# A change to a kernel

A Trainium2 kernel in raw Bass. Each change is traced through the code before it is run; then its result is given, and at the end why.

## The inputs

From the reference program:

~~~python
D_MODEL = 1024
BATCH = 1
SEQ = 512
DEPTH = 2
N_A_LAYERS = DEPTH // 2
N_B_LAYERS = DEPTH - N_A_LAYERS
D_SSM = D_MODEL
SSM_GROUP = 16
N_GROUPS = D_SSM // SSM_GROUP
STATE = 64
N_HEADS = 16
HEAD_DIM = 64
D_ATT = N_HEADS * HEAD_DIM
D_FF = 2816
CONV_W = 3
Q_BLOCK = 128
EPS = 1e-6
DT_MIN = 1e-3
DT_MAX = 1e-1
CTX_LEN = 256
GRID_W = 64
ROPE_BASE = 10000.0
GQA_HEADS = 8
GQA_KV_HEADS = 2
GQA_HEAD_DIM = 64
MLA_HEADS = 8
MLA_Q_RANK = 256
MLA_KV_RANK = 128
MLA_NOPE_DIM = 64
MLA_ROPE_DIM = 32
MLA_V_DIM = 64
ATTN_WIDTH = GQA_HEADS * GQA_HEAD_DIM + MLA_HEADS * MLA_V_DIM
ATTN_SPLITS = (GQA_HEADS * GQA_HEAD_DIM, GQA_KV_HEADS * GQA_HEAD_DIM, GQA_KV_HEADS * GQA_HEAD_DIM,
               MLA_Q_RANK, MLA_KV_RANK, MLA_ROPE_DIM, ATTN_WIDTH)
ATTN_IN = (GQA_HEADS + 2 * GQA_KV_HEADS) * GQA_HEAD_DIM + MLA_Q_RANK + MLA_KV_RANK + MLA_ROPE_DIM + ATTN_WIDTH
HY_WIDTH = D_MODEL
HY_ORDER = 2
HY_SHORT = 3
HY_BANDS = 16
HY_EMB = 1 + 2 * HY_BANDS
HY_FFN = 64
def setup_inputs(seed=0):
    out = dict(first_inputs(seed))
    for name, value in second_inputs(seed + 1).items():
        if name != "x":
            out[name + "_2"] = value
    return out
def setup_inputs(seed=0):
    import zlib
    import numpy as np
    out = dict(_drawn_inputs(seed))
    spreads = {}
    factors = {'norm_mix': 5.403,
     'norm_ffn': 2.794,
     'norm_kv': 5.363,
     'norm_final': 2.871,
     'ssm_a_re': 8.0,
     'ssm_b_re': 3.208,
     'ssm_b_im': 3.172,
     'ssm_c_re': 3.218,
     'ssm_c_im': 3.164,
     'ffn_conv_b': 8.0,
     'ctx_2': 3.129,
     'ada_b_2': 4.483,
     'norm_w_2': 4.952,
     'attn_q_norm_2': 8.0,
     'attn_k_norm_2': 8.0,
     'mla_q_norm_2': 8.0,
     'mla_kv_norm_2': 8.0,
     'hy_conv_b_2': 21.495,
     'hy_ffn_b1_2': 4.393,
     'hy_ffn_b2_2': 3.472,
     'hy_freq_2': 8.0}
    for name, (base, spread) in spreads.items():
        noise = np.random.default_rng([zlib.crc32(name.encode()), seed]).standard_normal(out[name].shape)
        drawn = base * np.exp(spread * noise) if base else spread * noise
        out[name] = __import__('jax').numpy.asarray(drawn.astype(out[name].dtype))
    for name, factor in factors.items():
        out[name] = (out[name] * factor).astype(out[name].dtype)
    return out
~~~

## The kernel

This version passes the check below. Parts that the changes do not touch are left out, as marked.

~~~python
from contextlib import ExitStack
import numpy as np
import concourse.bass as bass
from concourse import mybir
ALU = mybir.AluOpType
ACT = mybir.ActivationFunctionType
AX = mybir.AxisListType
F32 = mybir.dt.float32
P = 128
D = 1024
KT = D // P
L = 512
LC = 256
LA = LC + L
F = 2816
FT = F // P
# ... lines 17 to 23 left out
PANEL = 8 * 256
# ... lines 25 to 32 left out
COLS = {}
# ... lines 34 to 38 left out
    COLS[_name] = _n
    _n += _w
NCOLS = _n
MATS = {n: i for i, n in enumerate(("ident", "ones", "negtri", "negones", "blk", "rope", "ropem", "later"))}
def build(nc, A, out, dbg=None):
    ctx = ExitStack()
    with ctx:
# ... lines 46 to 49 left out
        X = sb("X", KT * L)[:, :].rearrange("p (k t) -> p k t", k=KT)
# ... lines 51 to 54 left out
        cols = sb("cols", NCOLS)
        sq = sb("sq", 4 * L)
        rms = sb("rms", L)
        scr = sb("scr", 4 * L)
        ada = sb("ada", 2 * 48)
        small = sb("small", 640)
        masks = ctx.enter_context(nc.sbuf_tensor("masks", [P, 2, P], mybir.dt.bfloat16))
        big = sb("big", 29760)
        psum = ctx.enter_context(nc.psum_tensor("psum", [P, 8, 512], F32))
        spec = nc.dram_tensor("spec", [2, 2, 2, P, 2048], F32, kind="Internal").ap()
        def mat(n):
            return mats[:, MATS[n] * P:(MATS[n] + 1) * P]
        def col(n, i=0, r=P):
            return cols[0:r, COLS[n] + i:COLS[n] + i + 1]
        bank_full = [sem(f"bank_full{b}") for b in range(8)]
        bank_free = [sem(f"bank_free{b}") for b in range(8)]
# ... lines 71 to 80 stand in the diff
        turn = [0]
        def take(pe, key, bank=None, n=1, release=None):
            if bank is None:
                bank = turn[0] % 8
                turn[0] += 1
            for r in {last_release[b] for b in range(bank, bank + n)} - {None}:
                pe.wait_ge(*r)
            filled[bank] += 1
            if release is None:
                freed[bank] += 1
                release = (bank_free[bank], freed[bank])
            for b in range(bank, bank + n):
                last_release[b] = release
            assert key not in tile, key
            tile[key] = (bank, filled[bank], release)
            return psum[:, bank:bank + n, :] if n > 1 else psum[:, bank, :]
        def ps(key, n=1):
            b = tile[key][0]
            return psum[:, b:b + n, :] if n > 1 else psum[:, b, :]
        def full(key):
            return bank_full[tile[key][0]], tile[key][1]
        def free(key):
            return tile[key][2]
        def fills(ins, key):
            ins.then_inc(bank_full[tile[key][0]], 1)
        def frees(ins, key):
            ins.then_inc(bank_free[tile[key][0]], 1)
        loads, occupant, loaded = [], [None] * SLOTS, [0] * SLOTS
        def panel(pe, src, kts, width=256):
            s = len(loads) % SLOTS
            loads.append([src, s, kts * width, occupant[s]])
            occupant[s] = None
            loaded[s] += 16
            pe.wait_ge(slot_full[s], loaded[s])
            return s, ring[:, s * PANEL:s * PANEL + kts * width].rearrange("p (k n) -> p k n", k=kts)
        def panel_done(s, after):
            occupant[s] = after
# ... lines 118 to 120 left out
        def bigv(at, w):
            return big[:, at:at + w]
# ... lines 123 to 137 left out
        A8 = sq[:, 1728:1856].rearrange("p (a r g) -> p a r g", a=2, r=2)
        CC = scr[:, 0:1024].rearrange("p (r g h) -> p r g h", r=2, g=GH)
        CT = scr[:, 1024:2048].rearrange("p (r g h) -> p r g h", r=2, g=GH)
        BRAW = bigv(P2, 1024).rearrange("p (r g h) -> p r g h", r=2, g=GH)
        BTMP = bigv(P2 + 1024, 1024).rearrange("p (r g h) -> p r g h", r=2, g=GH)
# ... lines 143 to 148 stand in the diff
        Q = bigv(12288, 4096).rearrange("p (k t) -> p k t", k=KT)
        O = bigv(16384, 4096).rearrange("p (k t) -> p k t", k=KT)
        ZW = 1280
# ... lines 152 to 171 left out
        Z0 = bigv(0, 4096).rearrange("p (k t) -> p k t", k=KT)
        Z1 = bigv(4096, 4096).rearrange("p (k t) -> p k t", k=KT)
        Z2 = bigv(8192, 4096).rearrange("p (k t) -> p k t", k=KT)
        ZT = Hb[:, :].rearrange("p (s n) -> p s n", s=4)
        YW = bigv(12288, 4096).rearrange("p (f a n) -> p f a n", f=2, a=4)
        DFT = bigv(16384, 4096)
        FWDC = DFT[:, 0:1024].rearrange("p (s k) -> p s k", s=4)
        FWDS = DFT[:, 1024:2048].rearrange("p (s k) -> p s k", s=4)
        INVC = DFT[:, 2048:3072].rearrange("p (f t) -> p f t", f=2)
        INVS = DFT[:, 3072:4096].rearrange("p (f t) -> p f t", f=2)
        SPEC = [bigv(20480 + 2048 * i, 2048) for i in range(2)]
        CS = bigv(24576, 2048).rearrange("p (a n) -> p a n", a=2)
        PD = bigv(26624, 2048)
        PO = scr[:, 0:2048]
        OCS = sq[:, 0:1024].rearrange("p (a n) -> p a n", a=2)
# ... lines 187 to 192 stand in the diff
        HID = sq[:, 0:1024].rearrange("p (a t) -> p a t", a=2)
        EMB = sq[:, 1024:1536]
        ARG = sq[:, 1536:2048]
        INVN = small[:, 600:616]
# ... lines 197 to 214 left out
        def _(pe):
# ... lines 216 to 230 left out
            def lin(name, w, nb, src, kts=KT, wait=None, n=L, ms=2, x_base=None):
                for p_ in range(nb):
                    s, wp = panel(pe, w[p_][:, :], kts)
# ... lines 234 to 247 left out
            for nb in range(4):
                s, wp = panel(pe, A["ssm_w_in"][nb][:, :], KT)
# ... lines 250 to 284 left out
            for t in range(8):
# ... lines 286 to 292 left out
                for r in range(2):
                    for g_ in range(4):
                        for gh in range(2):
                            c0 = (r * 4 + g_) * 64
# ... lines 297 to 300 left out
            for t in range(16):
                key = ("K", t)
                o = take(pe, key)
                if t == 0:
                    pe.wait_ge(S["ca_ready"], 1)
                for g_ in range(4):
                    g = 4 * t + g_
                    h0, gi = 64 * (g // GH), g % GH
                    for r, ca in enumerate((CAR, CAI)):
                        i = pe.matmul(o[0:16, g_ * P:(g_ + 1) * P], BB[h0:h0 + 64, r, gi, :],
# ... lines 311 to 330 stand in the diff
                o = take(pe, key)
                if t == 0:
                    pe.wait_ge(S["x_states"], 1)
# ... lines 334 to 357 left out
            lin("glu", A["ssm_w_glu"], 8, lambda k: YT[:, k, :], wait=yt_wait)
            def ffn(l):
                norm(f"ffn{l}")
                lin(f"up{l}", A[f"ffn_w_up{l}"], FT, lambda k: H[:, k, :], wait=h_wait)
                nh[0] += 8
                for nb in range(4):
                    keys = [(f"down{l}", 2 * nb + m) for m in range(2)]
                    os_ = [take(pe, k_, release=x_release(8 + 16 * l, k_[1])) for k_ in keys]
                    for kc in range(3):
                        kn = min(8, FT - 8 * kc)
                        s, wp = panel(pe, A[f"ffn_w_down{l}"][nb][:, kc * PANEL:kc * PANEL + kn * 256], kn)
                        for m in range(2):
                            for k in range(kn):
                                kk = 8 * kc + k
                                if nb == 0 and m == 0:
                                    pe.wait_ge(*free((f"up{l}", 2 * kk + 1)))
                                i = pe.matmul(os_[m], wp[:, k, m * P:(m + 1) * P], FA[:, kk, :], start=kk == 0,
                                              stop=kk == FT - 1)
                            if kc == 2:
# ... lines 377 to 385 stand in the diff
                for tp in range(2):
                    key = ("v", nb, tp)
                    o = take(pe, key)
                    for t_ in range(2):
                        for k in range(KT):
# ... lines 391 to 397 left out
            lin("q", A["attn_w_q"], 4, lambda k: H[:, k, :], wait=h_wait)
# ... lines 399 to 461 left out
            s, wp = panel(pe, A["in_kv"][0][:, :], KT)
# ... lines 463 to 479 left out
            s, wp = panel(pe, A["in_ckv"][0][:, :], KT, width=160)
# ... lines 481 to 497 left out
            s, wp = panel(pe, A["mla_w_uq"][0][:, :], 2, width=768)
# ... lines 499 to 505 left out
            s, wp = panel(pe, A["mla_w_ukv"][0][:, :], 1, width=1024)
# ... lines 507 to 527 left out
            def sm_scores(n):
# ... lines 529 to 538 left out
                for c in range(2):
                    ks = slice(c * 384, (c + 1) * 384)
# ... lines 541 to 579 left out
            lin("wo2", A["attn_w_out"], 4, lambda k: G2[:, k, :], wait=o2_wait, x_base=32)
            pe.wait_ge(S["hid_in"], 48)
# ... lines 582 to 584 left out
            pe.wait_ge(S["hid_ready"], 1)
            fills(pe.matmul(o[0:64, :], small[0:64, 64:128], HID[0:64, 0, :], start=True, stop=True), ("hid", 1))
            pe.wait_ge(S["hid_ready"], 2)
            pe.wait_ge(S["hid_one"], 1)
            pe.wait_ge(S["dft_in"], 16)
            for o_ in range(2):
                for hf in range(2):
                    u = 2 * o_ + hf
                    for d in range(2):
                        for t in range(4):
                            key = ("f", u, d, t)
                            o = take(pe, key)
                            c0 = (2 * o_ + d) * 1024 + hf * 512
                            fills(pe.matmul(o, HID[0:65, 1, t * P:(t + 1) * P], W3[0:65, c0:c0 + 512], start=True,
# ... lines 599 to 611 stand in the diff
                        for a, (tab, par) in enumerate(((FWDC, 0), (FWDC, 1), (FWDS, 0), (FWDS, 1))):
                            key = ("fs", u, f, a)
                            o = take(pe, key)
                            for t in range(2):
                                i = pe.matmul(o, tab[:, 2 * par + t, f * P:(f + 1) * P], FE[:, a // 2, 2 * par + t, :],
                                              start=t == 0, stop=t == 1)
                            fills(i, key)
            norm("nw1")
            for w in ("z0", "z1", "z2", "zg"):
# ... lines 621 to 664 stand in the diff
            norm("final2")
        @block.sync
        def _(sp):
            def put(dst, src, s):
                sp.dma_start(dst, src).then_inc(S[s], 16)
# ... lines 670 to 675 left out
            for src, s, w, after in loads:
                if after is not None:
                    sp.wait_ge(*after)
                sp.dma_start(ring[:, s * PANEL:s * PANEL + w], src).then_inc(slot_full[s], 16)
            sp.wait_ge(S["out_done"], 8)
            put(out[:, :, :], X[:, :, :], "phase")
            sp.wait_ge(S["phase"], 16)
        @block.scalar
        def _(act):
            steps = [0]
            def step(i):
                i.then_inc(S["act_step"], 1)
                steps[0] += 1
            def own():
                act.wait_ge(S["act_step"], steps[0])
# ... lines 691 to 706 left out
            def evac(key, dst, src=None, func=ACT.Copy, **kw):
                act.wait_ge(*full(key))
                frees(act.activation(dst, ps(key) if src is None else src, func, **kw), key)
# ... lines 710 to 758 left out
            def ffn(l):
                norm(f"ffn{l}", ready=x_wait)
                n_x[0] += 8
                def silu(m):
                    act.wait_ge(*free((f"up{l}", 2 * m)))
                    if m >= 2:
                        act.wait_ge(*free((f"up{l}", 2 * (m - 2) + 1)))
                    act.activation(SILU[:, m % 2, :], CONVG[:, m % 2, :], ACT.Silu).then_inc(S["silu_ready"], 1)
                for m in range(FT):
                    if m >= 2:
                        act.wait_ge(S["silu_ready"], FT * l + m - 1)
                    act.wait_ge(*full((f"up{l}", 2 * m)))
                    act.activation(CONVG[:, m % 2, :], ps((f"up{l}", 2 * m)), ACT.Identity,
                                   bias=col(f"conv{l}", 3 * FT + m), scale=col(f"conv{l}", 2 * FT + m)) \
                        .then_inc(S["conv_base"], 1)
                    if m >= 1:
                        silu(m - 1)
                silu(FT - 1)
# ... lines 777 to 852 left out
            def sm_evac(n):
                h, qt = n // 4, n % 4
                if qt == 0 and h >= 1:
                    act.wait_ge(*(full(("o2", (h - 1) // 2)) if h % 2 == 0 else (S["pt_used"], (h - 1) // 2 + 1)))
# ... lines 857 to 863 left out
            for i in range(2):
                act.wait_ge(S["arg_ready"], 2 + i)
                act.activation(HID[0:64, i, :], ARG[0:64, :], ACT.Sin).then_inc(S["hid_ready"], 1)
            for u in range(4):
# ... lines 868 to 878 stand in the diff
            for w in range(3):
                for t in range(8):
                    act.wait_ge(*full((f"z{w}", t)))
                    act.activation((Z0, Z1, Z2)[w][:, t, :], ps((f"z{w}", t)), ACT.Identity,
                                   bias=col("hyb", 8 * w + t), scale=col("hyw", 24 + 8 * w + t)) \
                        .then_inc(S["conv_base"], 1)
            for t in range(8):
# ... lines 886 to 913 stand in the diff
            steps = [0]
            def step(i):
                i.then_inc(S["pool_step"], 1)
                steps[0] += 1
            def own():
                pool.wait_ge(S["pool_step"], steps[0])
            pool.wait_ge(S["ssm_in"], 48)
            pool.wait_ge(S["pw_ready"], 1)
# ... lines 922 to 936 left out
            pool.dma_start(scr[0:16, 0:64], A["ssm_d"][:, :]).then_inc(S["d_in"], 16)
            pool.sem_inc(S["ca_ready"], 1)
            pool.wait_ge(*full(("bt", 15)))
            pool.memset(bigv(P1, 8192), 0.0).then_inc(S["t_zero"], 1)
            pool.wait_ge(S["d_in"], 16)
            dg = CT[0:16, :, :, :].rearrange("p r g h -> p (r g) h")
            pool.tensor_tensor(dg, mat("ident")[0:16, 0:16].rearrange("p (a h) -> p a h", a=1).broadcast_to([16, G, GS]),
                               scr[0:16, 0:64].rearrange("p (g a) -> p g a", a=1).broadcast_to([16, G, GS]), ALU.mult) \
                .then_inc(S["k_diag"], 1)
            for t in range(16):
# ... lines 947 to 952 stand in the diff
            pool.wait_ge(S["x_ready"], 32)
            for m in range(8):
                pool.wait_ge(*full(("down1", m)))
            pool.dma_start(XC[:, :, :], A["ctx"][:, :, :]).then_inc(S["ctx_in"], 16)
            pool.dma_start(ROPE[:, :, :], A["rope"][:, :, :]).then_inc(S["rope_in"], 16)
# ... lines 958 to 968 left out
            pool.dma_start(small[0:64, 0:128], A["hy_w12"][:, :]).then_inc(S["hid_in"], 16)
            pool.dma_start(EMB[0:33, :], A["emb"][:, :]).then_inc(S["hid_in"], 16)
            pool.dma_start(W3[0:65, :], A["hy_w3"][:, :]).then_inc(S["hid_in"], 16)
            pool.dma_start(DFT[:, :], A["dft"][:, :]).then_inc(S["dft_in"], 16)
# ... lines 973 to 978 stand in the diff
                    pool.dma_start(spec[u // 2, u % 2, f], SPO[:, :]).then_inc(S["spec_out"], 16)
            pool.wait_ge(S["spec_out"], 128)
            pool.wait_ge(S["z_ready"], 8)
            for u in range(8):
                if u == 0:
                    pool.dma_start(SPEC[0], spec[0, 0, 0]).then_inc(S["spec_in0"], 16)
                if u < 7:
                    v = u + 1
                    if v >= 2:
                        pool.wait_ge(S["yw_dve"], v - 1)
                        pool.wait_ge(S["yw_pool"], v - 1)
                    pool.dma_start(SPEC[v % 2], spec[v // 4, (v // 2) % 2, v % 2]).then_inc(S[f"spec_in{v % 2}"], 16)
                C, Sn, Kr, Qi = CS[:, 0, :], CS[:, 1, :], SPEC[u % 2][:, 0:1024], SPEC[u % 2][:, 1024:2048]
                pool.wait_ge(S[f"spec_in{u % 2}"], 16 * (u // 2 + 1))
                pool.wait_ge(S["cs_ready"], 2 * (u + 1))
                pool.wait_ge(*free(("sp", u, 0)))
                pool.wait_ge(*free(("sp", u, 2)))
# ... lines 996 to 1008 left out
        def _(dve):
            steps = [0]
            def step(i):
                i.then_inc(S["dve_step"], 1)
                steps[0] += 1
            def own():
                dve.wait_ge(S["dve_step"], steps[0])
            TT, TS, STT = dve.tensor_tensor, dve.tensor_scalar, dve.scalar_tensor_tensor
# ... lines 1017 to 1042 left out
            dve.tensor_copy(masks[:, 0, :], mat("ident")).then_inc(S["masks_ready"], 1)
# ... lines 1044 to 1104 left out
            dve.sem_inc(S["pw_ready"], 1)
# ... lines 1106 to 1144 left out
            dve.sem_inc(S["ba_ready"], 1)
# ... lines 1146 to 1149 left out
            for c in range(1, NC_ - 1):
# ... lines 1151 to 1153 left out
                own()
                step(TT(RTMP[:, 0, :, :], RTMP[:, 0, :, :], RTMP[:, 1, :, :], ALU.add))
                own()
# ... lines 1157 to 1176 stand in the diff
            for m in range(8):
                a_, b_ = ("glu", 2 * m), ("glu", 2 * m + 1)
                dve.wait_ge(*full(a_))
# ... lines 1180 to 1183 left out
                TT(X[:, m, :], X[:, m, :], t, ALU.add).then_inc(S["x_ready"], 1)
            def add_x(name, gatecol=None):
                for m in range(8):
                    key = (name, m)
                    dve.wait_ge(*full(key))
# ... lines 1189 to 1195 stand in the diff
                    key = (f"up{l}", 2 * m + 1)
                    dve.wait_ge(*full(key))
                    frees(TT(FA[:, m, :], ps(key), SILU[:, m % 2, :], ALU.mult), key)
                for m in range(FT):
                    key = (f"up{l}", 2 * m)
                    g, z = CONVG[:, m % 2, :], ps(key)
                    dve.wait_ge(S["conv_base"], FT * l + m + 1)
                    dve.wait_ge(*full(key))
                    step(STT(g[:, 1:L], z[:, 0:L - 1], col(f"conv{l}", FT + m), g[:, 1:L], ALU.mult, ALU.add))
                    own()
# ... lines 1206 to 1215 stand in the diff
                    dve.wait_ge(*full(key))
                    frees(dve.tensor_copy(VT[:, 2 * tp:2 * tp + 2, nb * 256:nb * 256 + 256],
                                          ps(key).rearrange("p (s n) -> p s n", s=2)), key)
            norm("mix1", lambda k: col("mix1", k), lambda k: H[:, k, :])
            for h in range(HEADS + 2):
                if h < HEADS:
# ... lines 1222 to 1225 left out
                    STT(SP[h % 2], z, 0.0, LN_[h % 2], ALU.max, ALU.add).then_inc(S["sp_raw"], 1)
# ... lines 1227 to 1327 left out
            for u in range(4):
                hf = u % 2
                if u:
                    for q in range(4):
                        dve.wait_ge(*full(("fs", u - 1, 1, q)))
                    dve.wait_ge(S["absr"], 8 * u)
# ... lines 1334 to 1345 left out
                for t in range(4):
                    TT(FE[:, 0, t, :], FR[:, 0, t, 0:512], FR[:, 1, t, 0:512], ALU.add).then_inc(S["evod"], 1)
                    TT(FE[:, 1, t, :], FR[:, 0, t, 0:512], FR[:, 1, t, 0:512], ALU.subtract).then_inc(S["evod"], 1)
# ... lines 1349 to 1358 stand in the diff
                    n = 2 * u + f
                    if n:
                        dve.wait_ge(S["spec_out"], 16 * n)
                    ev = [scr[:, 0:512], scr[:, 512:1024]]
                    ks = [("fs", u, f, a) for a in range(4)]
                    for a in (1, 3):
                        dve.wait_ge(*full(ks[a]))
                        frees(dve.tensor_copy(ev[a // 2], ps(ks[a])), ks[a])
                    dve.wait_ge(*free(ks[1]))
                    dve.wait_ge(*free(ks[3]))
                    dve.wait_ge(*full(ks[0]))
                    dve.wait_ge(*full(ks[2]))
# ... lines 1371 to 1375 left out
                    dve.wait_ge(*free(ks[0]))
                    dve.wait_ge(*free(ks[2]))
                    dve.sem_inc(S["spec_used"], 1)
            norm("nw1", lambda k: adac(1, 1, k), lambda k: H[:, k, :], shift=lambda k: adac(1, 0, k))
            for w in range(3):
                for t in range(8):
                    key = (f"z{w}", t)
                    g, z = (Z0, Z1, Z2)[w][:, t, :], ps(key)
                    dve.wait_ge(S["conv_base"], 2 * FT + 8 * w + t + 1)
# ... lines 1385 to 1388 left out
                    frees(i, key)
            for t in range(8):
                dve.wait_ge(*free(("zg", t)))
                dve.wait_ge(*free(("z2", t)))
                TT(Z2[:, t, :], Z2[:, t, :], scr[:, (t % 2) * L:(t % 2 + 1) * L], ALU.mult).then_inc(S["gate2"], 1)
# ... lines 1394 to 1444 stand in the diff
    r, c = w.shape
    return w.reshape(r // P, P, c // width, width).transpose(2, 1, 0, 3).reshape(c // width, P, r // P * width)
# ... lines 1447 to 1577 left out
~~~

## The check

Each version is built for the chip and then run in the instruction-level simulator with its race detector on. The run must end, and the outputs must be finite and agree with the reference within bounds. A version can fail by a data race, a semaphore race, a deadlock, NaN or inf, wrong values, a read of memory that it has not written, or a refusal by the build. The simulator fills memory that was never written with NaN and refuses most reads of bytes that still belong to an earlier tile. The race detector takes semaphore waits and drains, with what follows from them, as order. Queue order serves between TensorE's matmuls and transposes, except in the row-tile case below; on another engine it does not order a compute instruction's write after an earlier compute instruction's read, whatever the distance. It also counts as data races, when nothing orders them, two engines on one PSUM bank and 32-partition quadrant, reads included; two matmuls from different row tiles of one tiling mode into one bank and quadrant; and two Pool instructions in which different Q7 cores both read or both write the same 16 partitions, the cores being counted from each operand's start partition. A wait on an engine's compute instruction covers its earlier compute instructions. Most reads of SBUF or PSUM bytes last written under another tensor's name are refused, padding included.

## Change 1, to the kernel above

~~~diff
--- before.py
+++ after.py
@@ -71,10 +71,10 @@
         slot_full = [sem(f"slot_full{s}") for s in range(SLOTS)]
         S = {n: sem(n) for n in (
             "consts_in", "x_in", "ssm_in", "sq_ready", "sq_used", "h_ready", "x_ready", "dve_step", "act_step",
-            "pool_step", "ssm_par_act", "ba_ready", "pw_ready", "hid_one", "d_in", "masks_ready", "ca_ready", "bt_ready", "x_states", "k_diag", "t_zero", "t_in",
+            "pool_step", "ssm_par_act", "ba_ready", "pw_ready", "hid_one", "d_in", "ada_in0", "ada_in1", "ada_in2", "ada_step", "ada_sums", "masks_ready", "ca_ready", "bt_ready", "x_states", "k_diag", "t_zero", "t_in",
             "panel_read", "conv_base", "silu_ready", "kz_zero", "ln_ready", "sp_raw", "sp_ready", "cum_done",
             "w_ready", "pv_done", "s_lat", "ada_ready", "rope_in", "roped", "rot_used", "km_ready", "neg_max",
-            "p_raw", "p_ready", "pt_used", "hid_in", "hid_ready", "dec_in", "absr", "abs_used", "evod", "inv_ready", "spec_out",
+            "p_raw", "p_ready", "pt_used", "hid_in", "hid_ready", "dec_in", "absr", "abs_used", "abs_sum", "evod", "inv_ready", "spec_out",
             "spec_in0", "spec_in1", "spec_used", "os_ready", "yw_dve", "yw_pool", "cs_ready", "zs_ready", "z_ready", "gate2",
             "out_done", "ctx_in", "dft_in", "phase", "kpe_ready", "qkv_ready", "arg_ready", "dbg")}
         freed, filled, last_release, tile = [0] * 8, [0] * 8, [None] * 8, {}
@@ -143,6 +143,8 @@
         SM = small[:, :].rearrange("p (a g) -> p a g", g=32)
         FA = bigv(0, FT * L).rearrange("p (k t) -> p k t", k=FT)
         CONVG = bigv(FT * L, 2 * L).rearrange("p (k t) -> p k t", k=2)
+        ADW = [bigv(13312 + PANEL * i, PANEL).rearrange("p (k n) -> p k n", k=KT) for i in range(3)]
+        ADS = [bigv(13312 + 3 * PANEL + 3072 * i, 3072) for i in range(3)]
         SILU = bigv(FT * L + 2 * L, 2 * L).rearrange("p (k t) -> p k t", k=2)
         KZ = bigv(0, 8192).rearrange("p (h t) -> p h t", h=HEADS)
         VT = bigv(8192, 4096).rearrange("p (s n) -> p s n", s=4)
@@ -187,6 +189,7 @@
         FR = bigv(0, 8192).rearrange("p (d s n) -> p d s n", d=2, s=4)
         FE = bigv(8192, 4096).rearrange("p (d s n) -> p d s n", d=2, s=4)
         DEC = bigv(12288, 4096).rearrange("p (s n) -> p s n", s=4)
+        FSUM = bigv(28672, 512)
         FAB = [bigv(20480 + 512 * i, 512) for i in range(2)]
         SPO = bigv(21504, 2048)
         W3 = bigv(24576, 4096)
@@ -311,20 +314,6 @@
                                       ca[h0:h0 + 64, gi, 0:8, :].rearrange("p j h -> p (j h)"),
                                       start=r == 0, stop=r == 1)
                 fills(i, key)
-            for l in range(2):
-                n = 2 - l
-                key = ("ada", l)
-                o = take(pe, key)
-                pe.wait_ge(S["s_lat"], 1)
-                for p_ in range(12):
-                    s, wp = panel(pe, A[f"ada_w{l}"][p_][:, :], KT)
-                    for m in range(2):
-                        for k in range(KT):
-                            c0 = (2 * p_ + m) * 2
-                            i = pe.matmul(o[:, c0:c0 + n], wp[:, k, m * P:(m + 1) * P],
-                                          small[:, 616 + 2 * k:616 + 2 * k + n], start=k == 0, stop=k == KT - 1)
-                    i.then_inc(*((S["panel_read"], 1) if p_ < 11 else (bank_full[tile[key][0]], 1)))
-                    panel_done(s, (S["panel_read"], 11 * l + p_ + 1) if p_ < 11 else full(key))
             pe.wait_ge(S["t_in"], 128)
             for t in range(8):
                 key = ("Y", t)
@@ -377,9 +366,18 @@
                                 fills(i, keys[m])
                         if kc < 2:
                             i.then_inc(S["panel_read"], 1)
-                        panel_done(s, (S["panel_read"], 22 + 8 * l + 2 * nb + kc + 1) if kc < 2 else full(keys[1]))
+                        panel_done(s, (S["panel_read"], 8 * l + 2 * nb + kc + 1) if kc < 2 else full(keys[1]))
             ffn(0)
             norm("kv")
+            pe.wait_ge(S["ada_sums"], 36)
+            for i_ in range(3):
+                for t in range(6):
+                    key = ("ada", i_, t)
+                    o = take(pe, key)
+                    for q in range(4):
+                        i = pe.transpose(o[:, q * P:(q + 1) * P], ADS[i_][:, (4 * t + q) * P:(4 * t + q + 1) * P],
+                                         mat("ident"))
+                    fills(i, key)
             lin("k", A["kv_k"], 4, lambda k: H[:, k, :], wait=h_wait)
             for nb in range(4):
                 s, wp = panel(pe, A["kv_v"][nb][:, :], KT)
@@ -599,13 +597,10 @@
                                             stop=True), key)
                     key = ("nrm", u)
                     o = take(pe, key)
-                    for q in range(8):
-                        pe.wait_ge(S["absr"], 8 * u + q + 1)
-                        for c in range(4):
-                            i = pe.matmul(o[:, 4 * q + c:4 * q + c + 1], FAB[q % 2][:, c * P:(c + 1) * P],
-                                          mat("ones")[:, 0:1], start=True, stop=True)
-                        if q < 7:
-                            i.then_inc(S["abs_used"], 1)
+                    pe.wait_ge(S["abs_sum"], u + 1)
+                    for c in range(4):
+                        i = pe.matmul(o[:, c:c + 1], FSUM[:, c * P:(c + 1) * P], mat("ones")[:, 0:1], start=True,
+                                      stop=True)
                     fills(i, key)
                     pe.wait_ge(S["evod"], 8 * (u + 1))
                     for f in range(2):
@@ -621,44 +616,55 @@
                 lin(w, A["hy_in"][4 * ("z0", "z1", "z2", "zg").index(w):], 4, lambda k: H[:, k, :],
                     wait=h_wait if w == "z0" else None)
             nh[0] += 8
-            for o_ in range(2):
-                for hf in range(2):
-                    for t in range(4):
-                        key = ("zt", o_, hf, t)
+            def z_turn(o_, hf):
+                for t in range(4):
+                    key = ("zt", o_, hf, t)
+                    o = take(pe, key)
+                    for c in range(4):
+                        k = 4 * hf + c
+                        if t == 0:
+                            pe.wait_ge(S["z_ready"], 8 * o_ + k + 1)
+                        p0 = t // 2 + 256 * (t % 2)
+                        i = pe.transpose(o[:, c * P:(c + 1) * P], Z0[:, k, p0:p0 + 255:2], mat("ident"))
+                    fills(i, key)
+            def z_spectrum(o_, hf):
+                for f in range(2):
+                    u = 4 * o_ + 2 * hf + f
+                    for a, (tab, par) in enumerate(((FWDC, 0), (FWDC, 1), (FWDS, 0), (FWDS, 1))):
+                        key = ("sp", u, a)
                         o = take(pe, key)
-                        for c in range(4):
-                            k = 4 * hf + c
-                            if t == 0:
-                                pe.wait_ge(S["z_ready"], 8 * o_ + k + 1)
-                            p0 = t // 2 + 256 * (t % 2)
-                            i = pe.transpose(o[:, c * P:(c + 1) * P], Z0[:, k, p0:p0 + 255:2], mat("ident"))
+                        for t in range(2):
+                            if f == 0 and a in (0, 1):
+                                pe.wait_ge(*free(("zt", o_, hf, 2 * par + t)))
+                            i = pe.matmul(o, tab[:, 2 * par + t, f * P:(f + 1) * P],
+                                          ZT[:, 2 * par + t, hf * 512:hf * 512 + 512], start=t == 0, stop=t == 1)
                         fills(i, key)
-                for hf in range(2):
-                    for f in range(2):
-                        u = 4 * o_ + 2 * hf + f
-                        for a, (tab, par) in enumerate(((FWDC, 0), (FWDC, 1), (FWDS, 0), (FWDS, 1))):
-                            key = ("sp", u, a)
-                            o = take(pe, key)
-                            for t in range(2):
-                                if f == 0 and a in (0, 1):
-                                    pe.wait_ge(*free(("zt", o_, hf, 2 * par + t)))
-                                i = pe.matmul(o, tab[:, 2 * par + t, f * P:(f + 1) * P],
-                                              ZT[:, 2 * par + t, hf * 512:hf * 512 + 512], start=t == 0, stop=t == 1)
-                            fills(i, key)
-                    for c in range(4):
-                        key = ("y", o_, 4 * hf + c)
-                        o = take(pe, key)
-                        if c == 0:
-                            pe.wait_ge(S["yw_dve"], 2 * (2 * o_ + hf + 1))
-                            pe.wait_ge(S["yw_pool"], 2 * (2 * o_ + hf + 1))
-                        for par in range(2):
-                            for f in range(2):
-                                for q, tab in enumerate((INVC, INVS)):
-                                    i = pe.matmul(o[:, par * 256:par * 256 + 256],
-                                                  YW[:, f, 2 * q + par, c * P:(c + 1) * P],
-                                                  tab[:, f, par * 256:par * 256 + 256], start=f == 0 and q == 0,
-                                                  stop=f == 1 and q == 1)
-                        fills(i, key)
+            def z_back(o_, hf):
+                for c in range(4):
+                    key = ("y", o_, 4 * hf + c)
+                    o = take(pe, key)
+                    if c == 0:
+                        pe.wait_ge(S["yw_dve"], 2 * (2 * o_ + hf + 1))
+                        pe.wait_ge(S["yw_pool"], 2 * (2 * o_ + hf + 1))
+                    for par in range(2):
+                        for f in range(2):
+                            for q, tab in enumerate((INVC, INVS)):
+                                i = pe.matmul(o[:, par * 256:par * 256 + 256], YW[:, f, 2 * q + par, c * P:(c + 1) * P],
+                                              tab[:, f, par * 256:par * 256 + 256], start=f == 0 and q == 0,
+                                              stop=f == 1 and q == 1)
+                    fills(i, key)
+            z_turn(0, 0)
+            z_spectrum(0, 0)
+            z_turn(0, 1)
+            z_spectrum(0, 1)
+            z_back(0, 0)
+            z_turn(1, 0)
+            z_back(0, 1)
+            z_spectrum(1, 0)
+            z_turn(1, 1)
+            z_spectrum(1, 1)
+            z_back(1, 0)
+            z_back(1, 1)
             def z_wait(k):
                 pe.wait_ge(S["z_ready"], 16 + k + 1)
             lin("wo3", A["hy_w_out"], 4, lambda k: Z0[:, k, :], wait=z_wait, x_base=40)
@@ -868,11 +874,8 @@
                 for q in range(8):
                     d, t = q // 4, q % 4
                     act.wait_ge(*free(("f", u, d, t)))
-                    if u or q >= 2:
-                        if q >= 2:
-                            act.wait_ge(S["abs_used"], 7 * u + q - 1)
-                        else:
-                            act.wait_ge(*full(("nrm", u - 1)))
+                    if 8 * u + q >= 2:
+                        act.wait_ge(S["abs_used"], 8 * u + q - 1)
                     act.activation(FAB[q % 2], FR[:, d, t, 0:512], ACT.Abs).then_inc(S["absr"], 1)
             norm("nw1", ready=x_wait)
             n_x[0] += 8
@@ -886,28 +889,40 @@
                 if t >= 2:
                     act.wait_ge(S["gate2"], t - 1)
                 evac(("zg", t), scr[:, (t % 2) * L:(t % 2 + 1) * L], func=ACT.Silu)
-            for o_ in range(2):
-                for hf in range(2):
-                    for t in range(4):
-                        if o_ == 0 and hf == 0 and t == 0:
-                            act.wait_ge(*full(("zg", 7)))
-                        evac(("zt", o_, hf, t), ZT[:, t, hf * 512:hf * 512 + 512])
-                for hf in range(2):
-                    for f in range(2):
-                        u = 4 * o_ + 2 * hf + f
-                        if u:
-                            act.wait_ge(S["cs_ready"], 2 * u)
-                            act.wait_ge(*free(("sp", u - 1, 0)))
-                            act.wait_ge(*free(("sp", u - 1, 2)))
-                        for a, i in ((1, 0), (3, 1)):
-                            evac(("sp", u, a), OCS[:, i, :])
-                    for c in range(4):
-                        k = 4 * hf + c
-                        if 8 * o_ + k >= 2:
-                            act.wait_ge(*free(("y", (8 * o_ + k - 2) // 8, (8 * o_ + k - 2) % 8)))
-                        act.wait_ge(S["z_ready"], 8 * o_ + k + 1)
-                        act.activation(rms[:, 0:L] if k % 2 else sq[:, 1024:1536], Z0[:, k, :], ACT.Copy,
-                                       scale=col("skip", 8 * o_ + k)).then_inc(S["zs_ready"], 1)
+            def z_turn(o_, hf):
+                for t in range(4):
+                    if o_ == 0 and hf == 0 and t == 0:
+                        act.wait_ge(*full(("zg", 7)))
+                    evac(("zt", o_, hf, t), ZT[:, t, hf * 512:hf * 512 + 512])
+            def z_odd(o_, hf):
+                for f in range(2):
+                    u = 4 * o_ + 2 * hf + f
+                    if u:
+                        act.wait_ge(S["cs_ready"], 2 * u)
+                        act.wait_ge(*free(("sp", u - 1, 0)))
+                        act.wait_ge(*free(("sp", u - 1, 2)))
+                    for a, i in ((1, 0), (3, 1)):
+                        evac(("sp", u, a), OCS[:, i, :])
+            def z_skip(o_, hf):
+                for c in range(4):
+                    k = 4 * hf + c
+                    if 8 * o_ + k >= 2:
+                        act.wait_ge(*free(("y", (8 * o_ + k - 2) // 8, (8 * o_ + k - 2) % 8)))
+                    act.wait_ge(S["z_ready"], 8 * o_ + k + 1)
+                    act.activation(rms[:, 0:L] if k % 2 else sq[:, 1024:1536], Z0[:, k, :], ACT.Copy,
+                                   scale=col("skip", 8 * o_ + k)).then_inc(S["zs_ready"], 1)
+            z_turn(0, 0)
+            z_odd(0, 0)
+            z_turn(0, 1)
+            z_odd(0, 1)
+            z_skip(0, 0)
+            z_turn(1, 0)
+            z_skip(0, 1)
+            z_odd(1, 0)
+            z_turn(1, 1)
+            z_odd(1, 1)
+            z_skip(1, 0)
+            z_skip(1, 1)
             norm("final2", ready=x_wait)
         @block.gpsimd
         def _(pool):
@@ -947,6 +962,14 @@
                 pool.wait_ge(*free(("K", t)))
             pool.wait_ge(S["k_diag"], 1)
             pool.tensor_tensor(KA[0:16, :, 0:16], KA[0:16, :, 0:16], dg, ALU.add).then_inc(S["k_diag"], 1)
+            for m in range(16):
+                pool.wait_ge(*full(("glu", m)))
+            for n in range(24):
+                if n >= 3:
+                    q = n - 3
+                    pool.wait_ge(S["ada_sums"], 2 * q + 2 if q < 12 else 24 + q - 12 + 1)
+                pool.dma_start(bigv(13312 + PANEL * (n % 3), PANEL), A[f"ada_w{n // 12}"][n % 12][:, :]) \
+                    .then_inc(S[f"ada_in{n % 3}"], 16)
             for m in range(8):
                 pool.wait_ge(*full(("down0", m)))
             pool.memset(bigv(0, 8192), 0.0).then_inc(S["kz_zero"], 1)
@@ -973,6 +996,18 @@
             pool.dma_start(DEC[:, :, :], A["decay"][:, :, :]).then_inc(S["dec_in"], 16)
             pool.memset(HID[64:65, 1, :], 1.0).then_inc(S["hid_one"], 1)
             for u in range(4):
+                for q in range(8):
+                    pool.wait_ge(S["absr"], 8 * u + q + 1)
+                    if q == 0:
+                        if u:
+                            pool.wait_ge(*full(("nrm", u - 1)))
+                        i = pool.tensor_copy(FSUM, FAB[0])
+                    else:
+                        pool.wait_ge(S["abs_used"], 8 * u + q)
+                        i = pool.tensor_tensor(FSUM, FSUM, FAB[q % 2], ALU.add)
+                    i.then_inc(S["abs_used"], 1)
+                pool.wait_ge(S["abs_used"], 8 * u + 8)
+                pool.sem_inc(S["abs_sum"], 1)
                 for f in range(2):
                     n = 2 * u + f
                     pool.wait_ge(S["spec_used"], n + 1)
@@ -1157,20 +1192,6 @@
                 step(TT(XST[:, c + 1, :, :], XST[:, c + 1, :, :], RTMP[:, 0, :, :], ALU.add))
             own()
             dve.sem_inc(S["x_states"], 1)
-            for l in range(2):
-                n = 2 - l
-                dve.wait_ge(*full(("ada", l)))
-                av = ada[:, 48 * l:48 * l + 48].rearrange("p (m c) -> p m c", c=2)
-                pv = ps(("ada", l))[:, 0:48].rearrange("p (m c) -> p m c", c=2)
-                bv = cols[:, COLS[f"adab{l}"]:COLS[f"adab{l}"] + 24].rearrange("p (m a) -> p m a", a=1) \
-                    .broadcast_to([P, 24, n])
-                frees(TT(av[:, :, 0:n], pv[:, :, 0:n], bv, ALU.add), ("ada", l))
-                dve.wait_ge(*free(("ada", l)))
-                nv = cols[:, COLS[f"nw{l}"]:COLS[f"nw{l}"] + 8].rearrange("p (m a) -> p m a", a=1).broadcast_to([P, 8, n])
-                step(TS(av[:, 8:16, 0:n], av[:, 8:16, 0:n], 1.0, None, ALU.add))
-                own()
-                step(TT(av[:, 8:16, 0:n], av[:, 8:16, 0:n], nv, ALU.mult))
-                own()
             def adac(l, part, k, c=0):
                 o = 48 * l + (8 * part + k) * 2 + c
                 return ada[:, o:o + 1]
@@ -1189,7 +1210,51 @@
                     i = TT(X[:, m, :], ps(key), X[:, m, :], ALU.add) if gatecol is None else \
                         STT(X[:, m, :], ps(key), gatecol(m), X[:, m, :], ALU.mult, ALU.add)
                     i.then_inc(S["x_ready"], 1)
-            def ffn(l):
+            ADA = [(0, 0), (0, 1), (1, 0)]
+            used = [0]
+            def ada_panel(n):
+                l, p_ = n // 12, n % 12
+                if n == 0:
+                    dve.wait_ge(S["s_lat"], 1)
+                dve.wait_ge(S[f"ada_in{n % 3}"], 16 * (n // 3 + 1))
+                for k in range(KT):
+                    for v in range(2 - l):
+                        acc = ADS[2 * l + v][:, p_ * 256:p_ * 256 + 256]
+                        sv = small[:, 616 + 2 * k + v:617 + 2 * k + v]
+                        if k:
+                            dve.wait_ge(S["ada_step"], used[0] - (1 - l))
+                            i = STT(acc, ADW[n % 3][:, k, :], sv, acc, ALU.mult, ALU.add)
+                        else:
+                            i = TS(acc, ADW[n % 3][:, k, :], sv, None, ALU.mult)
+                        if k < KT - 1:
+                            i.then_inc(S["ada_step"], 1)
+                            used[0] += 1
+                        else:
+                            i.then_inc(S["ada_sums"], 1)
+            def ada_finish():
+                for i_, (l, v) in enumerate(ADA):
+                    for t in range(6):
+                        key = ("ada", i_, t)
+                        dve.wait_ge(*full(key))
+                        av = ada[:, 48 * l:48 * l + 48].rearrange("p (m c) -> p c m", c=2)[:, v, 4 * t:4 * t + 4]
+                        frees(dve.tensor_reduce(av, ps(key).rearrange("p (q n) -> p q n", q=4), AX.X, ALU.add), key)
+                for i_, (l, v) in enumerate(ADA):
+                    for t in range(6):
+                        dve.wait_ge(*free(("ada", i_, t)))
+                for l in range(2):
+                    n = 2 - l
+                    av = ada[:, 48 * l:48 * l + 48].rearrange("p (m c) -> p m c", c=2)
+                    bv = cols[:, COLS[f"adab{l}"]:COLS[f"adab{l}"] + 24].rearrange("p (m a) -> p m a", a=1) \
+                        .broadcast_to([P, 24, n])
+                    nv = cols[:, COLS[f"nw{l}"]:COLS[f"nw{l}"] + 8].rearrange("p (m a) -> p m a", a=1) \
+                        .broadcast_to([P, 8, n])
+                    step(TT(av[:, :, 0:n], av[:, :, 0:n], bv, ALU.add))
+                    own()
+                    step(TS(av[:, 8:16, 0:n], av[:, 8:16, 0:n], 1.0, None, ALU.add))
+                    own()
+                    step(TT(av[:, 8:16, 0:n], av[:, 8:16, 0:n], nv, ALU.mult))
+                    own()
+            def ffn(l, beside=None):
                 norm(f"ffn{l}", lambda k: col(f"ffn{l}", k), lambda k: H[:, k, :])
                 def gate(m):
                     dve.wait_ge(S["silu_ready"], FT * l + m + 1)
@@ -1206,10 +1271,16 @@
                     frees(STT(g[:, 2:L], z[:, 0:L - 2], col(f"conv{l}", m), g[:, 2:L], ALU.mult, ALU.add), key)
                     if m >= 1:
                         gate(m - 1)
+                    if beside is not None:
+                        beside(m)
                 gate(FT - 1)
+                if beside is not None:
+                    for n in range(FT, 24):
+                        beside(n)
                 add_x(f"down{l}")
-            ffn(0)
+            ffn(0, ada_panel)
             norm("kv", lambda k: col("kv", k), lambda k: H[:, k, :])
+            ada_finish()
             for nb in range(4):
                 for tp in range(2):
                     key = ("v", nb, tp)
@@ -1349,10 +1420,7 @@
                 key = ("nrm", u)
                 dve.wait_ge(*full(key))
                 sm = small[:, 596:600]
-                step(dve.tensor_reduce(sm, ps(key)[:, 0:32].rearrange("p (q c) -> p c q", c=4), AX.X, ALU.add))
-                own()
-                i = TS(sm, sm, float(L), None, ALU.mult)
-                frees(i, key)
+                frees(TS(sm, ps(key)[:, 0:4], float(L), None, ALU.mult), key)
                 dve.wait_ge(*free(key))
                 step(dve.reciprocal(INVN[:, 8 * (u // 2) + 4 * hf:8 * (u // 2) + 4 * hf + 4], sm))
                 for f in range(2):
@@ -1394,51 +1462,59 @@
             for t in range(8):
                 dve.wait_ge(*free(("z0", t)))
                 dve.sem_inc(S["z_ready"], 1)
-            for o_ in range(2):
+            def z_product(o_, hf):
+                for f in range(2):
+                    u = 4 * o_ + 2 * hf + f
+                    ks = [("sp", u, a) for a in range(4)]
+                    if u:
+                        dve.wait_ge(S["yw_pool"], u)
+                        dve.wait_ge(S["yw_dve"], u)
+                    for a in range(4):
+                        dve.wait_ge(*full(ks[a]))
+                    dve.wait_ge(*free(ks[1]))
+                    dve.wait_ge(*free(ks[3]))
+                    oc, os_ = OCS[:, 0, :], OCS[:, 1, :]
+                    cs_ = S["cs_ready"]
+                    TT(CS[:, 0, 0:512], ps(ks[0]), oc, ALU.add).then_inc(cs_, 1)
+                    frees(TT(CS[:, 0, 512:1024], ps(ks[0]), oc, ALU.subtract), ks[0])
+                    TT(CS[:, 1, 0:512], ps(ks[2]), os_, ALU.add).then_inc(cs_, 1)
+                    frees(TT(CS[:, 1, 512:1024], os_, ps(ks[2]), ALU.subtract), ks[2])
+                    dve.wait_ge(*free(ks[0]))
+                    dve.wait_ge(*free(ks[2]))
+                    dve.wait_ge(cs_, 2 * (u + 1))
+                    dve.wait_ge(S[f"spec_in{u % 2}"], 16 * (u // 2 + 1))
+                    C, Sn, Kr, Qi = CS[:, 0, :], CS[:, 1, :], SPEC[u % 2][:, 0:1024], SPEC[u % 2][:, 1024:2048]
+                    step(TT(PD[:, 0:1024], C, Kr, ALU.mult))
+                    step(TT(PD[:, 1024:2048], Sn, Qi, ALU.mult))
+                    own()
+                    step(TT(PD[:, 0:1024], PD[:, 0:1024], PD[:, 1024:2048], ALU.subtract))
+                    own()
+                    if u >= 2 and u % 2 == 0:
+                        dve.wait_ge(*full(("y", (u - 2) // 4, 4 * (((u - 2) // 2) % 2) + 3)))
+                    step(TT(YW[:, f, 0, :], PD[:, 0:512], PD[:, 512:1024], ALU.add))
+                    own()
+                    TT(YW[:, f, 1, :], PD[:, 0:512], PD[:, 512:1024], ALU.subtract).then_inc(S["yw_dve"], 1)
+            def z_back(o_, hf):
                 part = (Z1, Z2)[o_]
-                for hf in range(2):
-                    for f in range(2):
-                        u = 4 * o_ + 2 * hf + f
-                        ks = [("sp", u, a) for a in range(4)]
-                        if u:
-                            dve.wait_ge(S["yw_pool"], u)
-                            dve.wait_ge(S["yw_dve"], u)
-                        for a in range(4):
-                            dve.wait_ge(*full(ks[a]))
-                        dve.wait_ge(*free(ks[1]))
-                        dve.wait_ge(*free(ks[3]))
-                        oc, os_ = OCS[:, 0, :], OCS[:, 1, :]
-                        cs_ = S["cs_ready"]
-                        TT(CS[:, 0, 0:512], ps(ks[0]), oc, ALU.add).then_inc(cs_, 1)
-                        frees(TT(CS[:, 0, 512:1024], ps(ks[0]), oc, ALU.subtract), ks[0])
-                        TT(CS[:, 1, 0:512], ps(ks[2]), os_, ALU.add).then_inc(cs_, 1)
-                        frees(TT(CS[:, 1, 512:1024], os_, ps(ks[2]), ALU.subtract), ks[2])
-                        dve.wait_ge(*free(ks[0]))
-                        dve.wait_ge(*free(ks[2]))
-                        dve.wait_ge(cs_, 2 * (u + 1))
-                        dve.wait_ge(S[f"spec_in{u % 2}"], 16 * (u // 2 + 1))
-                        C, Sn, Kr, Qi = CS[:, 0, :], CS[:, 1, :], SPEC[u % 2][:, 0:1024], SPEC[u % 2][:, 1024:2048]
-                        step(TT(PD[:, 0:1024], C, Kr, ALU.mult))
-                        step(TT(PD[:, 1024:2048], Sn, Qi, ALU.mult))
-                        own()
-                        step(TT(PD[:, 0:1024], PD[:, 0:1024], PD[:, 1024:2048], ALU.subtract))
-                        own()
-                        if u >= 2 and u % 2 == 0:
-                            dve.wait_ge(*full(("y", (u - 2) // 4, 4 * (((u - 2) // 2) % 2) + 3)))
-                        step(TT(YW[:, f, 0, :], PD[:, 0:512], PD[:, 512:1024], ALU.add))
-                        own()
-                        TT(YW[:, f, 1, :], PD[:, 0:512], PD[:, 512:1024], ALU.subtract).then_inc(S["yw_dve"], 1)
-                    for c in range(4):
-                        k = 4 * hf + c
-                        key = ("y", o_, k)
-                        dve.wait_ge(*full(key))
-                        dve.wait_ge(S["zs_ready"], 8 * o_ + k + 1)
-                        zs = rms[:, 0:L] if k % 2 else sq[:, 1024:1536]
-                        frees(STT(Z0[:, k, :].rearrange("p (t a) -> p a t", a=2),
-                                  ps(key).rearrange("p (a t) -> p a t", a=2), INVN[:, 8 * o_ + k:8 * o_ + k + 1],
-                                  zs.rearrange("p (t a) -> p a t", a=2), ALU.mult, ALU.add), key)
-                        dve.wait_ge(*free(key))
-                        TT(Z0[:, k, :], Z0[:, k, :], part[:, k, :], ALU.mult).then_inc(S["z_ready"], 1)
+                for c in range(4):
+                    k = 4 * hf + c
+                    key = ("y", o_, k)
+                    dve.wait_ge(*full(key))
+                    dve.wait_ge(S["zs_ready"], 8 * o_ + k + 1)
+                    zs = rms[:, 0:L] if k % 2 else sq[:, 1024:1536]
+                    frees(STT(Z0[:, k, :].rearrange("p (t a) -> p a t", a=2),
+                              ps(key).rearrange("p (a t) -> p a t", a=2), INVN[:, 8 * o_ + k:8 * o_ + k + 1],
+                              zs.rearrange("p (t a) -> p a t", a=2), ALU.mult, ALU.add), key)
+                    dve.wait_ge(*free(key))
+                    TT(Z0[:, k, :], Z0[:, k, :], part[:, k, :], ALU.mult).then_inc(S["z_ready"], 1)
+            z_product(0, 0)
+            z_product(0, 1)
+            z_back(0, 0)
+            z_back(0, 1)
+            z_product(1, 0)
+            z_product(1, 1)
+            z_back(1, 0)
+            z_back(1, 1)
             add_x("wo3", lambda m: adac(1, 2, m))
             norm("final2", lambda k: col("final2", k), lambda k: X[:, k, :], sig="out_done")
 def _panels(w, width=256):
~~~

### Trace

1. The hunks, in order.
 - Semaphores: `ada_in0..2`, `ada_step`, `ada_sums`, `abs_sum` are added.
 - Views: `ADW` is three 2048-column slots from 13312 of `big`, `ADS` three 3072-column sums from 19456, `FSUM` is 28672:29184.
 - PE: the two `("ada", l)` matmul groups go, together with the `s_lat` wait and 22 `panel_read` increments, and the ffn `panel_done` count drops its 22. After `norm("kv")` there are 18 tiles of transposes of `ADS`. The `nrm` tile takes four matmuls from `FSUM`.
 - PE, ACT and DVE: the z loops are cut into functions and called in a new order.
 - ACT: the `abs_used` wait changes.
 - Pool: 24 weight DMAs run after the glu tiles, and a running sum goes into `FSUM`.
 - DVE: `ada_panel(n)` runs beside `ffn(0)`, `ada_finish` runs after norm kv, and the `nrm` reduce goes.

2. Space. `ADW` ends at 13312 + 6144 = 19456, and `ADS` ends at 19456 + 9216 = 28672. `FA` ends at 11264, `CONVG` at 12288 and `SILU` at 13312, so the slots touch none of them. `FSUM` begins where `W3` ends (24576 + 4096 = 28672) and stops at 29184, below 29760. Every range is inside `big` and disjoint.

3. Weight DMAs. Is a slot overwritten while it is still being read? For n=3, q=0, the wait is `ada_sums` >= 2. Panel 0 adds one for v=0 and one for v=1 at k=7, so 2 means both last reads are done. For n=14, q=11, the wait is 24. For n=15, q=12, it is 25. For n=23, q=20, it is 33, the count after panel 20. DVE waits `16 * (n // 3 + 1)`, and each slot has its own semaphore with one transfer outstanding. The slots are safe once the region is free. The wait on all glu tiles covers PE's reads; other earlier users of the region stand in left-out lines.

4. The DVE sums, first panel (l=0, two vectors). The printed wait is `dve.wait_ge(S["ada_step"], used[0] - (1 - l))`, that is used - 1.
 - k=0: TS v0 makes used 1, TS v1 makes it 2.
 - k=1, v0 waits 1, which is the write of `ADS[0]` at k=0. It makes used 3. v1 waits 2, the write of `ADS[1]` at k=0, and makes used 4.
 - k=3: used starts at 6. v0 waits 5, the k=2 write of v0. v1 waits 6, the k=2 write of v1. Both match.
 - k=6: v0 performs increment 13, v1 performs increment 14, so used is 14.

5. k=7 of the same panel. v0 waits 14 - 1 = 13, its own k=6 write. At k=7 the branch `if k < KT - 1` is not taken: the instruction increments `ada_sums`, and `used[0]` stays 14. Then v1 also waits 14 - 1 = 13. Its accumulator `ADS[1][:, 0:256]` was last read and written by the k=6 v1 instruction, which is increment 14. Does another wait cover it? Between the two stand only the v0 k=7 STT and a wait on 13. There is no wait on 14, no wait on `ada_sums` by DVE, no `own()` and no drain. A wait on increment 13 covers what came before it, while the k=6 v1 STT came after.

6. Can queue order stand in? The k=6 v1 STT reads `acc`, and the k=7 v1 STT writes the same 256 columns. That is a write after an earlier read on DVE, which queue order does not order at any distance. The read after write is open as well: the Trainium skill's page "VectorE: DVE Perf Modes" says the pipeline drain does not make a same-engine read-after-write safe without a semaphore. It also says one intervening operation removed the stale values on silicon, but the check asks for an ordering wait. The pair is unordered.

7. Other panels. Panel 1 begins at used 14 and ends at 28: v1 at k=7 waits 27 while its k=6 write is increment 28. The same gap recurs in all twelve l=0 panels. For l=1 the wait is used - 0, every prior increment, so k=7 waits its own k=6 write and holds. Panel 23 gives the last `ada_sums`, 24 + 12 = 36, which is what PE waits for.

8. `ada_finish`. Each transpose puts 128 column sums on partitions, and the reduce over 128 columns completes the contraction. The output view is `[P, 4]` with step 2, chunks 4t..4t+3. All 18 frees are awaited before the bias add. PE fills eight banks, then needs frees that DVE issues with no further PE dependency, since norm kv comes earlier on both. This part holds.

9. `FSUM`. Pool at q=0 of u>0 waits for `full(("nrm", u - 1))`, PE's last read. At q it waits `abs_used` >= 8u + q, the previous add. ACT at index j = 8u + q waits j - 1, which is the consumption of j - 2 in the same `FAB` buffer. `abs_sum` rises after a wait on 8u + 8. All operands are SBUF, legal for Pool. Closed.

10. The z order, tried for a cycle. Bank turns run zt(0,0), sp0, sp1, zt(0,1), sp2, sp3, y(0,0). y(0,0) reuses the sp2 banks; DVE frees sp2 before its u=2 wait on y(0,3), so that wait can be met. zt(1,0) reuses the sp3 banks, freed by product u=3 after y(0,3). zt(1,0) needs `z_ready` 12 from `z_back(0, 0)`, whose skip terms ACT issues ahead of `z_turn(1, 0)`. At u=4 DVE waits y(0,7), which PE issues before `z_spectrum(1, 0)`. No cycle shows.

11. Counts. `panel_read` now starts at zero for the ffn: l=0 gives 1 to 8, l=1 gives 9 to 16, matching the removed 22.

12. Weighing. No deadlock or wrong extent shows in printed lines. The missing order in step 5 is in the program text and is met in the first panel on any schedule. The values would probably still be right, but the detector should report the two accumulator accesses on DVE. The forecast is a data race on `ADS[1]` at k=7.

Verdict before the run: it fails with a data race (chance of passing: 5 in 100).

### Result

The version failed with a data race.

~~~text
RaceCondition: Single-core race (core 0)
READ(big) without proper synchronization with prior op WRITE(big) which is DVE instruction #436, but this READ is only synchronized with DVE instructions through #435.
Prior Instruction I-8932 : DVE TensorScalarPtr wait:S[ada_step]>=12 out=[dt.float32@big_set+22528:[[29760, 128], [1, 256]]] in=[dt.float32@big_set+14848:[[29760, 128], [1, 256]], dt.float32@small_set+629:[[640, 128], [1, 1]], dt.float32@big_set+22528:[[29760, 128], [1, 256]]] op0=AluOpType.mult reverse0=False op1=AluOpType.add reverse1=False apply_transpose=False is_tensor_scalar_addr=False is_scalar_tensor_tensor=True is_tensor_tensor_scan=False negate_second_output=False  update:S[ada_step]++1
Current Instruction I-8936 : DVE TensorScalarPtr wait:S[ada_step]>=13 out=[dt.float32@big_set+22528:[[29760, 128], [1, 256]]] in=[dt.float32@big_set+15104:[[29760, 128], [1, 256]], dt.float32@small_set+631:[[640, 128], [1, 1]], dt.float32@big_set+22528:[[29760, 128], [1, 256]]] op0=AluOpType.mult reverse0=False op1=AluOpType.add reverse1=False apply_transpose=False is_tensor_scalar_addr=False is_scalar_tensor_tensor=True is_tensor_tensor_scan=False negate_second_output=False  update:S[ada_sums]++1
~~~

## Trying a fix

Step 5 found it: `big_set+22528` is `ADS[1]`, and `small_set+629` and `+631` are its k=6 and k=7 scalars. I-8936 waits 13, while I-8932 makes `ada_step` 14. Only the last v=1 wait must rise by one, in every l=0 panel (step 7).

~~~diff
--- before.py
+++ after.py
@@ -1223,5 +1223,5 @@
                         sv = small[:, 616 + 2 * k + v:617 + 2 * k + v]
                         if k:
-                            dve.wait_ge(S["ada_step"], used[0] - (1 - l))
+                            dve.wait_ge(S["ada_step"], used[0] - (1 - l) + (v if k == KT - 1 else 0))
                             i = STT(acc, ADW[n % 3][:, k, :], sv, acc, ALU.mult, ALU.add)
                         else:
~~~

At k=7 the first vector still waits 13 and the second now waits 14, both already issued, so no deadlock arises; later panels shift alike and l=1 keeps v=0. No count or space changes. The first race may have hidden one in the new users of `big`, in the z order, or in left-out lines. Those printed paths trace clean, which leaves a moderate risk. Chance of passing: 85 in 100.

The patched version passed the check.

The run confirms that this single expression removes the reported race and that no other fault stops the check; the patched version was not run on a chip. The patch cures the fault: it adds only the order that the sum itself needs, and v=0 keeps its old wait. Nothing of the change is given up, and the l=1 panels keep their counts. The doubts about left-out lines did not come true in this run.

## Why change 1 failed

A wait on an earlier instruction of the same engine orders only what that count covers, and off TensorE each step of an accumulation must have a wait or an explicit drain that covers the previous write of its own sum. The rule is the race detector's, as the check states it. Before the change, TensorE accumulated these products in PSUM in queue order, and DVE waited for the full bank, so no DVE chain needed such counts.

On a chip, one DVE operation (v=0 at k=7) stands between the two. The VectorE page reports that one intervening operation removed the stale read, so likely only the checker objects; not run on a chip.

The trace in hindsight. The forecast before the run was right, by the real cause, and step 5 decided it. Step 2 is false in "Every range is inside `big` and disjoint": `W3`, 24576:28672, which it names, overlaps `ADS[1]` (22528:25600) and `ADS[2]` (25600:28672); `W3` is loaded later. The counts 2, 24, 25 and 33 in step 3 and 36 in step 7 hold. The patched version keeps the DMA slot waits, the `FSUM` chain and the z order, and it passed, so the check bears out what steps 3, 9 and 10 found for them. Step 3 left earlier users of the region to left-out lines, and the passing run reports no fault there.

To carry over. Where interleaved accumulator chains wait on a running count minus a fixed offset, recount the last trip if its instructions increment a different semaphore: the offset that fits the middle trips can then miss the previous write.
